# A change to a kernel

A Trainium2 kernel in raw Bass. Each change is traced through the code before it is run; then its result is given, and at the end why.

## The inputs

From the reference program:

~~~python
D_MODEL = 1024
BATCH = 1
SEQ = 2048
DEPTH = 1
EPS = 1e-6
HEAD_DIM = 64
GLA_HEADS = 4
GLA_DK = 48
GLA_DV = 96
GLA_WIDTH = GLA_HEADS * GLA_DV
GLA_GATE_RANK = 16
GLA_GATE_TEMP = 16.0
GLA_CHUNK = 64
LRU_WIDTH = 256
LRU_BLOCKS = 8
LRU_BLOCK = LRU_WIDTH // LRU_BLOCKS
LRU_C = 8.0
LRU_CONV = 4
SWA_HEADS = 6
SWA_WIDTH = SWA_HEADS * HEAD_DIM
DILATED_PATTERNS = ((128, 1), (512, 4), (2048, 16))
SWA_BLOCK = 128
ROPE_THETA = 500000.0
ROPE_DIM = HEAD_DIM // 4
MIX_WIDTH = GLA_WIDTH + LRU_WIDTH + SWA_WIDTH
FFN_DIM = 2816
FFN_CONV = 3
IN_SPLITS = (GLA_HEADS * GLA_DK, GLA_HEADS * GLA_DK, GLA_WIDTH, GLA_WIDTH, GLA_GATE_RANK,
             LRU_WIDTH, LRU_WIDTH, SWA_WIDTH, SWA_WIDTH, SWA_WIDTH)
IN_COLS = sum(IN_SPLITS)
kernel_name = 'hymba_style_gla_rglru_dilated_swa_trunk'
_drawn_inputs = setup_inputs
def setup_inputs(seed: int = 0) -> dict:
    key = jax.random.key(seed)
    ks = jax.random.split(key, 22)
    a0 = jax.random.uniform(ks[12], (DEPTH, LRU_WIDTH), jnp.float32, minval=0.9, maxval=0.999)
    a_base = a0 ** (1.0 / LRU_C)
    lru_lambda = jnp.log(a_base) - jnp.log1p(-a_base)
    return {
        'x': jax.random.normal(ks[0], (BATCH, SEQ, D_MODEL), jnp.float32),
        'norm_mix': _gain(ks[1], (DEPTH, D_MODEL)),
        'w_in': _normal(ks[2], (DEPTH, D_MODEL, IN_COLS), D_MODEL ** -0.5),
        'gla_w_gate': _normal(ks[3], (DEPTH, GLA_GATE_RANK, GLA_HEADS * GLA_DK), GLA_GATE_RANK ** -0.5),
        'gla_b_gate': _normal(ks[4], (DEPTH, GLA_HEADS * GLA_DK), 0.1),
        'gla_norm': _gain(ks[5], (DEPTH, GLA_DV)),
        'lru_conv_w': _normal(ks[6], (DEPTH, LRU_CONV, LRU_WIDTH), LRU_CONV ** -0.5),
        'lru_conv_b': _normal(ks[7], (DEPTH, LRU_WIDTH), 0.02),
        'lru_w_a': _normal(ks[8], (DEPTH, LRU_BLOCKS, LRU_BLOCK, LRU_BLOCK), LRU_BLOCK ** -0.5),
        'lru_b_a': _normal(ks[9], (DEPTH, LRU_WIDTH), 0.1),
        'lru_w_x': _normal(ks[10], (DEPTH, LRU_BLOCKS, LRU_BLOCK, LRU_BLOCK), LRU_BLOCK ** -0.5),
        'lru_b_x': _normal(ks[11], (DEPTH, LRU_WIDTH), 0.1),
        'lru_lambda': lru_lambda,
        'lru_norm': _gain(ks[13], (DEPTH, LRU_WIDTH)),
        'swa_norm': _gain(ks[14], (DEPTH, SWA_WIDTH)),
        'w_out': _normal(ks[15], (DEPTH, MIX_WIDTH, D_MODEL), MIX_WIDTH ** -0.5),
        'norm_ffn': _gain(ks[16], (DEPTH, D_MODEL)),
        'ffn_w_up': _normal(ks[17], (DEPTH, D_MODEL, 2 * FFN_DIM), D_MODEL ** -0.5),
        'ffn_conv_w': _normal(ks[18], (DEPTH, FFN_CONV, 2 * FFN_DIM), FFN_CONV ** -0.5),
        'ffn_conv_b': _normal(ks[19], (DEPTH, 2 * FFN_DIM), 0.02),
        'ffn_w_down': _normal(ks[20], (DEPTH, FFN_DIM, D_MODEL), FFN_DIM ** -0.5),
        'norm_final': _gain(ks[21], (D_MODEL,)),
    }
def setup_inputs(seed=0):
    import zlib
    import numpy as np
    out = dict(_drawn_inputs(seed))
    spreads = {}
    factors = {'gla_b_gate': 4.209, 'lru_b_a': 5.98, 'lru_b_x': 4.622, 'ffn_conv_b': 4.633}
    for name, (base, spread) in spreads.items():
        noise = np.random.default_rng([zlib.crc32(name.encode()), seed]).standard_normal(out[name].shape)
        drawn = base * np.exp(spread * noise) if base else spread * noise
        out[name] = __import__('jax').numpy.asarray(drawn.astype(out[name].dtype))
    for name, factor in factors.items():
        out[name] = (out[name] * factor).astype(out[name].dtype)
    return out
~~~

## The kernel

This version passes the check below. Parts that the changes do not touch are left out, as marked.

~~~python
from contextlib import ExitStack
import numpy as np
import concourse.bass as bass
from concourse import mybir
F32 = mybir.dt.float32
F32R = mybir.dt.float32r
BF16 = mybir.dt.bfloat16
ALU = mybir.AluOpType
ACT = mybir.ActivationFunctionType
AX = mybir.AxisListType
P = 128
D = 1024
KT = D // P
S = 2048
NB = 512
BLOCKS = S // NB
# ... lines 17 to 20 left out
GH = 4
# ... lines 22 to 24 left out
CH = 128
# ... lines 26 to 40 left out
STAGED_AT = FRONT_ORIGIN - 12288
X_RING = 3
QK_FIRST = FRONT_ORIGIN + 45088
ATTENTION_CONSTS = FRONT_ORIGIN + 61056
MASKED = 188416
LARGEST = float(np.finfo(np.float32).max)
HD = 64
# ... lines 48 to 51 left out
def product(pe, out, w_hi, w_lo, x_hi, x_lo, steps, x_ready=None, ready_before=0):
    n = len(w_hi)
    for k in steps:
# ... lines 55 to 58 left out
        last = pe.matmul(out, w_lo[k], x_hi[k], start=False, stop=(k == n - 1))
    return last
def three_passes(pe, out, w_hi, w_lo, x_hi, x_lo, first, last, resumed=False):
    pe.matmul(out, w_hi, x_hi, start=first, stop=False, skip_group_check=resumed)
    pe.matmul(out, w_hi, x_lo, start=False, stop=False, skip_group_check=resumed)
    return pe.matmul(out, w_lo, x_hi, start=False, stop=last, skip_group_check=resumed)
def mixer_front(nc, x_t, norm_gain, w_tiles, rope, proj_t, gate_w, gate_b, chunk_starts, causal, ident, gla_gain, lr_consts, lr_gate_w, mix_t,
                stored, first_in, qk_first, idb, ident_bf, mask, masks):
    with ExitStack() as ctx:
# ... lines 68 to 79 left out
        staged = nc.alloc_sbuf_tensor_at("ip_staged", [P, 2, NB], F32, offset=STAGED_AT)
# ... lines 81 to 108 left out
        scores = placed("gl_scores", [P, GH, CH], 25088)
# ... lines 110 to 211 left out
        scores_ready = sem("gl_scores_ready")
# ... lines 213 to 228 left out
        def blk(b):
            return slice(b * NB, (b + 1) * NB)
# ... lines 231 to 249 left out
        def _(sp):
# ... lines 251 to 268 left out
            def store(n):
# ... lines 270 to 272 left out
                elif is_rope(n):
# ... lines 274 to 276 left out
                sp.dma_start(proj_t[t][:, blk(b)], staged[:, n % 2, :]).then_inc(stored[n % 2], 16)
# ... lines 278 to 313 left out
            def gl_load_low(j):
                at = slice(j * CH, (j + 1) * CH)
# ... lines 316 to 319 left out
            def gl_load_qkv(j):
                at = slice(j * CH, (j + 1) * CH)
# ... lines 322 to 327 left out
            def gl_load_r(j):
                at = slice(j * CH, (j + 1) * CH)
# ... lines 330 to 338 left out
            def load_first_of_attention():
# ... lines 340 to 342 left out
                sp.dma_start(idb[:, :], ident_bf).then_inc(first_in, 16)
                sp.dma_start(mask[:, :, :], masks).then_inc(first_in, 16)
                for a, t in ((0, T_CQ), (1, T_CK)):
                    sp.dma_start(qk_first[:, a, :, :], proj_t[t:t + GROUPS, :, blk(0)].rearrange("g p s -> p g s")).then_inc(first_in, 16)
# ... lines 347 to 390 left out
        def _(pool):
            pool.wait_ge(gain_in, 16)
            def scale_weights(t):
# ... lines 394 to 398 left out
                pool.tensor_tensor(at, at, gain[:, :].unsqueeze(2).to_broadcast([P, KT, P]),
# ... lines 400 to 404 left out
            def rotate(n):
# ... lines 406 to 410 left out
                pool.tensor_tensor(staged[:, n % 2, :], staged[:, n % 2, :], tables[:, n % 2, 0, :], ALU.mult).then_inc(rp_cos, 1)
# ... lines 412 to 432 left out
        def _(act):
# ... lines 434 to 457 left out
            def curve(n):
                act.wait_ge(bank_free, 8 + n + 1)
                at = staged[:, n % 2, :]
# ... lines 461 to 614 left out
        def _(dve):
# ... lines 616 to 643 left out
            def drain(n):
                dve.wait_ge(product_done, n + 1)
                dve.wait_ge(stored[n % 2], 16 * (n // 2 + 1))
                at, bank, scale = staged[:, n % 2, :], banks[bank_of(n)][:, :], rstd[:, blk(place(n)[1])]
                if T_CQ <= place(n)[0] < T_CK:
                    dve.scalar_tensor_tensor(out=at, in0=bank, scalar=HD ** -0.5, in1=scale, op0=ALU.mult, op1=ALU.mult).then_inc(bank_free, 1)
                else:
                    dve.tensor_tensor(at, bank, scale, ALU.mult).then_inc(bank_free, 1)
            def turn_pairs(n):
# ... lines 653 to 655 left out
                elif ropes_up_to(n) == 1:
                    dve.wait_ge(lr_out_ready, LT * BLOCKS)
                dve.stream_shuffle(turned_pair[:, n % 2, :], staged[:, n % 2, :], ROTATE).then_inc(rp_turned, 1)
            def add_rotated(n):
                dve.wait_ge(rp_sin, ropes_up_to(n))
                dve.wait_ge(rp_cos, ropes_up_to(n))
                at = staged[:, n % 2, :]
# ... lines 663 to 709 left out
            def gl_zero():
                dve.memset(scores[:, :, :], 0.0).then_inc(gl_zeroed, 1)
# ... lines 712 to 716 left out
            def gl_decays(j):
# ... lines 718 to 727 left out
                mid = halves(cum[:, :, :])[:, :, 31:32].to_broadcast([P, 2 * GP, 64])
# ... lines 729 to 734 left out
                end = cum[:, :, CH - 1:CH].to_broadcast([P, GP, CH])
                dve.tensor_tensor(k_end[:, j % 2, :, :], end, cum[:, :, :], ALU.subtract).then_inc(ends_ready, 1)
                border = cum[:, :, 63:64].to_broadcast([P, GP, 64])
# ... lines 738 to 761 left out
            def gl_mask(j):
# ... lines 763 to 765 left out
                for b in range(2):
                    sc = scores[:, :, :].rearrange("p (m b) i -> p m b i", b=2)[:, :, b, :]
# ... lines 768 to 770 left out
                ins.then_inc(scores_ready, 1)
# ... lines 772 to 786 left out
            def gl_scale_outputs(j):
# ... lines 788 to 790 left out
                dve.tensor_tensor(o_n[:, :].rearrange("p (h v) -> p h v", v=DV), o_all[:, j % 4, :].rearrange("p (h v) -> p h v", v=DV),
                                  gl_rstd[:, j % 4, :].unsqueeze(2).to_broadcast([P, GH, DV]), ALU.mult).then_inc(o_n_ready, 1)
# ... lines 793 to 857 left out
        def _(pe):
# ... lines 859 to 875 left out
            def project(n, first, last):
                t, b = place(n)
                p = t % 2
                ins = product(pe, banks[bank_of(n)][:, :],
                              [w_hi[:, p, k, :] for k in range(KT)], [w_lo[:, p, k, :] for k in range(KT)],
                              [x_hi[:, k, blk(b)] for k in range(KT)], [x_lo[:, k, blk(b)] for k in range(KT)],
                              range(first, last), x_ready if n < FIRST and t == 0 else None, KT * b)
                if last == KT:
# ... lines 884 to 929 left out
            def gl_inner(j):
# ... lines 931 to 933 left out
                for h in range(GH):
                    m, b = h // 2, h % 2
                    rows = slice(64 * b, 64 * b + DK)
# ... lines 937 to 953 left out
            def gl_output(j, h):
                if h == 0:
                    pe.wait_ge(scores_ready, j + 1)
# ... lines 957 to 960 left out
                pe.matmul(out, scores[:, h, :], v_tok[:, h * DV:(h + 1) * DV], start=True, stop=False)
# ... lines 962 to 1006 left out
HEADS = 6
GROUPS = HEADS // 2
DILATIONS = (1, 4, 16)
SPAN = 128
TILES_0 = S // SPAN
DOUBLE = 8
FIRST_1 = TILES_0 + DOUBLE
TURNS = FIRST_1 + TILES_0
OW = HD + 1
ROW = HEADS * (OW + 1)
NEG = HEADS * OW
CW = HEADS * HD
# ... lines 1019 to 1021 left out
def attention_blocks():
# ... lines 1023 to 1027 left out
    for b in range(S // (DILATIONS[1] * SPAN)):
        for r in range(DILATIONS[1]):
            yield 1, r, b
def dilated_attention(nc, proj_t, ident, swa_gain, v_scratch, o_scratch, mix_t, w_down, s_t,
                      proj_stored, first_in, qk_first, idb, mask, w_slabs, w_loaded, w_first_loaded, mix_loaded, out_stored, w_raw, mix_in, w_first, mix_fifth, mix_even_hi):
    with ExitStack() as ctx:
# ... lines 1034 to 1040 left out
        qkv = sb("qkv", [P, 3, GROUPS, S])
        idf = sb("idf", [P, P])
        gain = sb("gain", [P, GROUPS])
        eps = sb("eps", [P, 1])
        q_s = sb("q_s", [P, 2, GROUPS, 2 * SPAN])
        k_s = sb("k_s", [P, 2, GROUPS, 2 * SPAN])
        v_tok = sb("v_tok", [P, V_RING, HEADS, OW])
        probs = sb("probs", [P, GROUPS, 4 * SPAN])
        probs_t = sb("probs_t", [P, GROUPS, 4 * SPAN])
# ... lines 1050 to 1058 left out
        out = sb("out", [P, 2, GROUPS, NB])
        w_sums = sb("w_sums", [P, W_RING, 4, OC * P])
        masked = nc.alloc_sbuf_tensor_at("at_masked", [P, GROUPS, 2, 2 * SPAN], F32, offset=MASKED)
        def bank(name, n=1):
            return ctx.enter_context(nc.psum_tensor("at_" + name, [P, n * NB], F32))
        s_pair = [bank(f"s{i}", 2)[:, :].rearrange("p (h k) -> p h k", h=2) for i in range(2)]
# ... lines 1065 to 1073 left out
        qk_in = [sem(f"qk_in{b}") for b in range(BLOCKS)]
        values_in = [sem(f"values_in{b}") for b in range(BLOCKS)]
        cleared = sem("cleared")
        q_staged = sem("q_staged")
        staged = sem("staged")
        scores_ready = sem("scores_ready")
        max_ready = sem("max_ready")
        probs_ready = sem("probs_ready")
# ... lines 1082 to 1109 left out
        def blk(b):
            return slice(b * NB, (b + 1) * NB)
        def double(j):
            return TILES_0 <= j < FIRST_1
        def tokens(a, j):
            pat, r, b = blocks[j]
            at = qkv[:, a, :, :]
            if pat == 2:
                return at.rearrange("p g (i c q) -> p g q c i", c=4, q=4)[:, :, r, 2 * b:2 * b + 2, :]
            dil = DILATIONS[pat]
            first = dil * SPAN * b + r
            return at[:, :, first:first + dil * (SPAN - 1) + 1:dil]
        def tokens_before(a, j):
            pat, r, b = blocks[j]
            dil = DILATIONS[pat]
            first = dil * SPAN * max(b - 1, 0) + r
            return qkv[:, a, :, first:first + dil * (SPAN - 1) + 1:dil]
        def rows_of(scratch, j):
            pat, r, b = blocks[j]
            if pat == 2:
                return scratch.rearrange("(i c q) w -> q i c w", c=4, q=4)[r, :, 2 * b:2 * b + 2, :]
            dil = DILATIONS[pat]
            first = dil * SPAN * b + r
            return scratch[first:first + dil * (SPAN - 1) + 1:dil, :].unsqueeze(1)
        def v_slot(j):
            return 2 * (j - TILES_0) % V_RING if double(j) else j % V_RING
        def v_half(j, half):
            pat, r, b = blocks[j]
            if pat == 2:
                return v_slot(j) + half
            if b == 0:
                return v_slot(j) if half == 0 else (v_slot(j) + V_RING - 1 if pat == 0 else v_slot(j) + 4) % V_RING
            return v_slot(j) if half else (j - (1 if pat == 0 else 4)) % V_RING
        def v_known(engine, j):
            if j < TILES_0:
                engine.wait_ge(v_ready, j + 1)
            elif double(j):
                engine.wait_ge(v_in[v_slot(j)], 16 * ((j - TILES_0) // 4 + 1))
            else:
                engine.wait_ge(v_in[v_slot(j)], 16 * ((j - FIRST_1) // V_RING + 1 + (2 if v_slot(j) % 2 == 0 else 0)))
        def parts(j):
            return 2 if double(j) else 1
        def first(j):
            return not double(j) and blocks[j][2] == 0
        def width(j):
            return SPAN if first(j) else 2 * SPAN
# ... lines 1156 to 1162 stand in the diff
            return weight[:, i % 2, which, 0:parts(i), :].unsqueeze(3).to_broadcast([P, parts(i), HEADS, OW])
        def sums_at(i):
            return o_sb[:, i % 2, 0:parts(i), 0:NEG]
        def rows_at(i):
            return rows[:, (i - TILES_0) % R_RING, 0:parts(i), 0:NEG]
        @block.sync
        def _(sp):
            def load_one(b, a, t, landed):
                sp.dma_start(qkv[:, a, :, blk(b)], proj_t[t:t + GROUPS, :, blk(b)].rearrange("g p s -> p g s")).then_inc(landed[b], 16)
            def store_sums(i):
                if i < TILES_0:
                    sp.wait_ge(o_taken, i + 1)
                    sp.wait_ge(neg_saved, i + 1)
                else:
                    sp.wait_ge(joined, i - TILES_0 + 1)
                sp.dma_start(rows_of(o_scratch[0 if i < TILES_0 else 1], i), o_sb[:, i % 2, 0:parts(i), :]).then_inc(stored[i % 2], 16)
            def store_values(b):
                sp.wait_ge(v_ready, b + 1)
                sp.dma_start(v_scratch[b * SPAN:(b + 1) * SPAN, :], v_tok[:, v_slot(b), :, :].rearrange("p h d -> p (h d)")).then_inc(v_stored, 16)
            def load_values(j):
                if j == TILES_0:
                    sp.wait_ge(v_stored, 16 * TILES_0)
                if double(j):
                    sp.wait_ge(o_done, min(TILES_0, 8 + 2 * (j - TILES_0) + 3) if j < TILES_0 + 4 else j - 4 + 1)
                elif j < FIRST_1 + V_RING:
                    sp.wait_ge(o_done, FIRST_1 - 4 + v_slot(j) // 2 + 1)
                else:
                    sp.wait_ge(o_done, j - 4 + 1)
                at = v_slot(j)
                sp.dma_start(v_tok[:, at:at + parts(j), :, :].rearrange("p c h d -> p c (h d)"), rows_of(v_scratch, j)).then_inc(v_in[at], 16)
            def load_rows(j):
                m = j - TILES_0
                if j < FIRST_1:
# ... lines 1196 to 1203 left out
                sp.dma_start(rows[:, m % R_RING, 0:parts(j), :], rows_of(o_scratch[0 if j < FIRST_1 else 1], j)).then_inc(rows_in[m % R_RING], 16)
# ... lines 1205 to 1230 left out
            for b in range(BLOCKS):
                load_one(b, 0, T_CQ, qk_in)
                load_one(b, 1, T_CK, qk_in)
                if b:
                    load_one(b, 2, T_CV, values_in)
            for j in range(TURNS):
# ... lines 1237 to 1251 left out
                if TILES_0 <= j and j + 2 < TURNS:
                    load_values(j + 2)
                if TILES_0 <= j - 2 < FIRST_1:
                    store_sums(j - 2)
                if TILES_0 <= j and j + 2 < TURNS:
                    load_rows(j + 2)
                if j >= FIRST_1 + 8 and (j - FIRST_1) % 4 == 0:
                    store_out((j - FIRST_1) // 4 - 2)
                if j + 3 == TURNS:
# ... lines 1261 to 1263 left out
            for p in range(2):
                sp.wait_ge(stored[p], 16 * FIRST_1 // 2)
        @block.gpsimd
        def _(pool):
            def stage(j):
                if j >= TILES_0 + 2:
                    pool.wait_ge(scores_ready, GROUPS * (j - 1))
                elif j == TILES_0:
                    for b in range(BLOCKS):
                        pool.wait_ge(qk_in[b], 32)
                if double(j):
                    for c in range(2):
                        pool.tensor_copy(k_s[:, j % 2, :, c * SPAN:(c + 1) * SPAN], tokens(1, j)[:, :, c, :]).then_inc(staged, 1)
                else:
                    pool.tensor_copy(k_s[:, j % 2, :, 0:SPAN], tokens_before(1, j)).then_inc(staged, 1)
                    pool.tensor_copy(k_s[:, j % 2, :, SPAN:2 * SPAN], tokens(1, j)).then_inc(staged, 1)
                    pool.tensor_copy(q_s[:, j % 2, :, 0:SPAN], tokens(0, j)).then_inc(staged, 1)
            def log_weights(i):
                m = i - TILES_0
                n = parts(i)
# ... lines 1284 to 1297 left out
            def make_diagonal(i):
                f = i - FIRST_1
# ... lines 1300 to 1303 left out
                    pool.wait_ge(turned_out, f - 1)
                pool.tensor_scalar(diagonal[:, i % 2, :], idf[:, :], ss[:, i % 2, :], None, ALU.mult).then_inc(diagonal_ready, 1)
            def sum_weights(i):
                pool.wait_ge(neg_saved, i + 3)
                pool.wait_ge(w_in[i % W_RING], 32 * (i // W_RING + 1))
                at = w_sums[:, i % W_RING, :, :]
                pool.tensor_tensor(at[:, 3, :], at[:, 2, :], at[:, 3, :], ALU.add).then_inc(w_summed, 1)
                pool.wait_ge(w_summed, 4 * i + 1)
                pool.tensor_tensor(at[:, 2, :], at[:, 0, :], at[:, 2, :], ALU.subtract).then_inc(w_summed, 1)
                pool.wait_ge(w_summed, 4 * i + 2)
                pool.tensor_tensor(at[:, 0, :], at[:, 3, :], at[:, 0, :], ALU.subtract).then_inc(w_summed, 1)
                pool.wait_ge(w_summed, 4 * i + 3)
                pool.tensor_tensor(at[:, 1, :], at[:, 1, :], at[:, 0, :], ALU.subtract).then_inc(w_summed, 1)
            pool.memset(v_tok[:, :, :, :], 1.0).then_inc(ones_set, 1)
            for i in range(KP):
                sum_weights(i)
            for j in range(TILES_0 - 1, TURNS + 4):
                if j + 1 < FIRST_1:
                    stage(j + 1)
                if TILES_0 <= j - 2 < TURNS:
                    weigh(j - 2)
                    join(j - 2)
                if FIRST_1 <= j - 3 < TURNS:
                    make_diagonal(j - 3)
                if FIRST_1 <= j + 1 < TURNS:
                    stage(j + 1)
                if TILES_0 <= j - 1 < TURNS:
                    log_weights(j - 1)
        def staged_after(j):
            return 2 * (j - TILES_0 + 1) if double(j) else 2 * DOUBLE + 3 * (j - FIRST_1 + 1)
# ... lines 1334 to 1340 stand in the diff
                for hh in range(2):
                    for c in range(parts(j)):
                        at = slice(2 * SPAN * hh + n * c, 2 * SPAN * hh + n * (c + 1))
                        negated = j >= FIRST_1
                        ins = act.activation(probs[:, g, at], (masked[:, g] if negated else scores_at(j, g))[:, hh, n * c:n * (c + 1)], ACT.Exp,
                                             bias=neg[:, j % 2, c, 2 * g + hh:2 * g + hh + 1], scale=-1.0 if negated else 1.0)
                ins.then_inc(probs_ready, 1)
            def turned_odd(i):
                act.wait_ge(pt_done, GROUPS * i + 2)
                if i:
                    act.wait_ge(o_done, i)
                act.activation(used(i, probs_t[:, 1, :]), used(i, t_bank[(i + 1) % 2][:, :]), ACT.Copy).then_inc(pt_odd, 1)
            def take_values(b):
                act.wait_ge(vt_done, b + 1)
                if b == 0:
                    act.wait_ge(ones_set, 1)
                if b >= V_RING:
                    act.wait_ge(o_done, b - V_RING + 2)
                    act.wait_ge(v_stored, 16 * (b - V_RING + 1))
                act.activation(v_tok[:, v_slot(b), :, 0:HD], v_bank[:, 0:CW].rearrange("p (h d) -> p h d", h=HEADS), ACT.Copy).then_inc(v_ready, 1)
            def stage_queries(j):
                if j == TILES_0:
                    for b in range(BLOCKS):
                        act.wait_ge(qk_in[b], 32)
                if j >= TILES_0 + 2:
                    act.wait_ge(scores_ready, GROUPS * (j - 1))
                act.activation(q_s[:, j % 2, :, :].rearrange("p g (c i) -> p g c i", c=2), tokens(0, j), ACT.Copy).then_inc(q_staged, 1)
            def weights(i):
                act.wait_ge(apart, 2 * (i - TILES_0 + 1))
                at = weight[:, i % 2, :, 0:parts(i), :]
                act.activation(at, at, ACT.Exp).then_inc(weight_ready, 1)
            def norm(i):
                f = i - FIRST_1
                act.wait_ge(o_f_ready, f + 1)
                if f >= 2:
                    act.wait_ge(diagonal_ready, f - 1)
                if f:
                    act.wait_ge(squared, f)
                act.activation(squares[:, :], o_f[:, i % 2, :], ACT.Square, accum_out=ss[:, i % 2, :]).then_inc(squared, 1)
                act.wait_ge(squared, f + 1)
                act.activation(ss[:, i % 2, :], ss[:, i % 2, :], ACT.Ln, bias=eps[:, :], scale=1.0 / CW).then_inc(ln_ready, 1)
                act.wait_ge(ln_ready, f + 1)
                act.activation(ss[:, i % 2, :], ss[:, i % 2, :], ACT.Exp, scale=-0.5).then_inc(rstd_ready, 1)
            act.preload_act_table_set("natural_log_exp_and_others")
            act.wait_ge(cleared, 1)
# ... lines 1386 to 1398 stand in the diff
                if j < TILES_0:
                    take_values(j)
                if TILES_0 <= j + 2 < FIRST_1:
                    stage_queries(j + 2)
                if FIRST_1 <= j - 2 < TURNS:
                    norm(j - 2)
                if j == TURNS:
                    act.wait_ge(w_first_loaded, 16)
                    act.activation(w_first[:, 0, :, :], w_raw[:, 0, :, 0:P], ACT.Copy).then_inc(first_hi_ready, 1)
                if j == TURNS + 1:
                    for k in range(4):
                        act.wait_ge(mix_loaded[k], 16)
                        act.activation(mix_even_hi[:, k, :], mix_in[:, k, :], ACT.Copy)
        @block.vector
# ... lines 1413 to 1419 stand in the diff
                    dve.wait_ge(apart, 2 * (j - 1 - TILES_0))
                at = scores_at(j, g)
                if double(j):
                    dve.tensor_reduce(neg[:, j % 2, :, 2 * g:2 * g + 2].rearrange("p c h -> p h c"), at.rearrange("p h (c k) -> p h c k", c=2),
                                      AX.X, ALU.max, negate=True).then_inc(max_ready, 1)
                elif j < FIRST_1:
                    dve.tensor_reduce(neg[:, j % 2, 0, 2 * g:2 * g + 2], at[:, :, 0:width(j)], AX.X, ALU.max, negate=True).then_inc(max_ready, 1)
                else:
                    dve.wait_ge(probs_ready, GROUPS * (j - 1) + g + 1)
                    for hh in range(2):
                        cols = slice(0, width(j))
                        ins = dve.tensor_tensor_reduce(masked[:, g, hh, cols], at[:, hh, cols], mask[:, 0 if first(j) else 1, cols], -1.0, LARGEST,
                                                       ALU.add, ALU.min, neg[:, j % 2, 0, 2 * g + hh:2 * g + hh + 1])
                    ins.then_inc(max_ready, 1)
            def turned_even(i, g):
                dve.wait_ge(pt_done, GROUPS * i + (g + 1))
                if i:
                    dve.wait_ge(o_done, i)
                dve.tensor_copy(used(i, probs_t[:, g, :]), used(i, t_bank[(i + g) % 2][:, :])).then_inc(pt_even, 1)
            def find_low(i):
                m, n = i - TILES_0, parts(i)
                dve.wait_ge(rows_in[m % R_RING], 16 * (m // R_RING + 1))
                dve.wait_ge(max_ready, GROUPS * (i + 1))
                dve.wait_ge(stored[i % 2], 16 * (min(i, FIRST_1) // 2))
                if m >= 2:
                    dve.wait_ge(apart, 2 * (m - 1))
                dve.tensor_tensor(o_sb[:, i % 2, 0:n, NEG:ROW], neg[:, i % 2, 0:n, :], rows[:, m % R_RING, 0:n, NEG:ROW], ALU.min
                                  ).then_inc(low_ready, 1)
            def take_sums(i):
                dve.wait_ge(o_done, i + 1)
                if i < TILES_0:
# ... lines 1451 to 1453 left out
                    dve.wait_ge(max_ready, GROUPS * (i + 1))
                    dve.tensor_copy(o_sb[:, i % 2, 0, NEG:ROW], neg[:, i % 2, 0, :]).then_inc(neg_saved, 1)
                else:
                    dve.wait_ge(weight_ready, i - TILES_0 + 1)
                    if i >= FIRST_1 + 2:
                        dve.wait_ge(o_f_ready, i - FIRST_1 - 1)
                    else:
                        dve.wait_ge(stored[i % 2], 16 * (i // 2))
                    dve.tensor_tensor(per_head(sums_at(i)), per_head(o_pair[:, 0:parts(i), 0:NEG]), weight_of(i, 0), ALU.mult).then_inc(o_taken, 1)
            def take_outputs(i):
                f = i - FIRST_1
                b, r = f // 4, f % 4
                dve.wait_ge(turned_out, f + 1)
                if f == 0:
                    dve.wait_ge(gain_in, 16)
                if r == 0 and b >= 2:
                    dve.wait_ge(out_stored[b % 2], 16 * (b // 2))
                dve.tensor_tensor(out[:, b % 2, :, r::4], v_bank[:, 0:CW].rearrange("p (g i) -> p g i", g=GROUPS),
                                  gain[:, :].unsqueeze(2).to_broadcast([P, GROUPS, SPAN]), ALU.mult).then_inc(out_ready, 1)
            def normalise(i):
                f = i - FIRST_1
                dve.wait_ge(joined, i - TILES_0 + 1)
                if f:
                    dve.wait_ge(o_f_ready, f)
                total = per_head(sums_at(i))[:, 0, :, :]
                dve.reciprocal(inverse[:, :, :], total[:, :, HD:OW]).then_inc(inverted, 1)
                dve.wait_ge(inverted, f + 1)
                if f >= 2:
                    dve.wait_ge(squared, f - 1)
                    dve.wait_ge(turned_out, f - 1)
                dve.tensor_tensor(o_f[:, i % 2, :].rearrange("p (h d) -> p h d", d=HD), total[:, :, 0:HD],
                                  inverse[:, :, :].to_broadcast([P, HEADS, HD]), ALU.mult).then_inc(o_f_ready, 1)
# ... lines 1486 to 1495 stand in the diff
                    dve.wait_ge(first_hi_ready, 1)
                    dve.tensor_tensor(w_first[:, 1, :, :], w_raw[:, 0, :, 0:P], w_first[:, 0, :, :].bitcast(F32), ALU.subtract)
                if 0 <= j - 1 < TURNS:
                    turned_even(j - 1, 2)
                if FIRST_1 <= j - 4:
                    take_outputs(j - 4)
                if j < TURNS:
                    maxima(j, 2)
                if TILES_0 <= j - 1 < TURNS:
                    find_low(j - 1)
                if 0 <= j - 1 < TURNS:
                    take_sums(j - 1)
        @block.tensor
        def _(pe):
            pe.wait_ge(first_in, 64)
            def turn_values(b):
                if b % 4 == 0:
                    pe.wait_ge(values_in[b // 4], 16)
                if b == 0:
                    pe.wait_ge(consts_in, 16)
                if b:
                    pe.wait_ge(v_ready, b)
# ... lines 1518 to 1556 stand in the diff
                    pe.wait_ge(pt_even, 2 * i + 1)
                elif i:
                    pe.wait_ge(pt_odd, i) if g == 0 else pe.wait_ge(pt_even, 2 * i)
                for c in range(0, 4, 2 if first(i) else 1):
                    ins = pe.transpose(t_bank[(i + g) % 2][:, c * SPAN:(c + 1) * SPAN], probs[:, g, c * SPAN:(c + 1) * SPAN], idf[:, :])
                ins.then_inc(pt_done, 1)
            def sums(i, g):
                if g == 1:
                    pe.wait_ge(pt_odd, i + 1)
                else:
                    pe.wait_ge(pt_even, 2 * i + (1 if g == 0 else 2))
                if g == 0:
                    v_known(pe, i)
                    if i:
                        pe.wait_ge(o_taken, i)
                    if i == TILES_0:
                        pe.wait_ge(v_ready, TILES_0)
                for hh in range(2):
                    h = 2 * g + hh
                    for half in range(1 if first(i) else 2):
                        to = o_pair[:, half if double(i) else 0, h * OW:(h + 1) * OW]
                        at = slice((2 * hh + half) * SPAN, (2 * hh + half + 1) * SPAN)
                        ins = pe.matmul(to, probs_t[:, g, at], v_tok[:, v_half(i, half), h, :], start=half == 0 or double(i),
                                        stop=half == 1 or double(i) or first(i))
                if g == GROUPS - 1:
                    ins.then_inc(o_done, 1)
            def turn_outputs(i):
                f = i - FIRST_1
                pe.wait_ge(diagonal_ready, f + 1)
                if f:
                    pe.wait_ge(out_ready, f)
                else:
                    pe.wait_ge(o_taken, FIRST_1)
                for g in range(GROUPS):
                    ins = pe.matmul(v_bank[:, g * SPAN:(g + 1) * SPAN], o_f[:, i % 2, g * SPAN:(g + 1) * SPAN], diagonal[:, i % 2, :],
                                    start=True, stop=True)
                ins.then_inc(turned_out, 1)
# ... lines 1594 to 1614 stand in the diff
                    sums(j - 1, 2)
def shape_constants():
    def bf16_bits(v):
        return (np.ascontiguousarray(v).view(np.uint32) >> 16).astype(np.uint16)
    rot = HD // 4
    inv = (np.float32(500000.0) ** (-np.arange(0, rot, 2, dtype=np.float32) / np.float32(rot))).astype(np.float32)
    angle = np.arange(S, dtype=np.float32)[None, :] * inv[:, None]
    rope = np.zeros((P, 2, S), np.float32)
    rope[:, 0] = 1.0
    for head in range(2):
        lo = slice(head * HD, head * HD + rot // 2)
        hi = slice(head * HD + rot // 2, head * HD + rot)
        rope[lo, 0] = rope[hi, 0] = np.cos(angle)
        rope[lo, 1], rope[hi, 1] = -np.sin(angle), np.sin(angle)
    q = np.arange(SPAN)[:, None]
    k = np.arange(SPAN)[None, :]
    masks = np.full((P, 3, 2 * SPAN), -1e30, np.float32)
    masks[:, 0, :SPAN] = np.where(k <= q, 0.0, -1e30)
    masks[:, 1, :SPAN] = np.where(k >= q, 0.0, -1e30)
    masks[:, 1, SPAN:] = np.where(k <= q, 0.0, -1e30)
    masks[:, 2, :SPAN] = masks[:, 2, SPAN:] = np.where(k <= q, 0.0, -1e30)
    ident = np.eye(P, dtype=np.float32)
    return {"rope": rope, "masks": bf16_bits(masks), "ident": ident,
            "ident_bf": bf16_bits(ident)}
FFN = 2816
PAIRS = FFN // P
OUT_SLABS = KT // 2
HALVES = 2
HALF = S // HALVES
# ... lines 1644 to 1653 left out
def output_projection(nc, block, used, mix_t, x_t, w_slabs, norm_gain, rstd, x2_t, h_t, origin, w_loaded, mix_loaded, out_stored,
                      w_raw, mix_in, w_first, mix_fifth, mix_even,
                      x2_stored, h_in, slab_in, slabs, h_raw, h_lo, h_hi, slab, slab_sums, slot, squares, total):
    with ExitStack() as ctx:
# ... lines 1658 to 1701 left out
        def blk(b):
            return slice(b * NB, (b + 1) * NB)
# ... lines 1704 to 1776 left out
        def _(act):
# ... lines 1778 to 1780 left out
            def weights_high(n):
                act.wait_ge(w_loaded[n % 2], 16 * (n // 2 + 1))
                to = slice(n * 2 * P, (n + 1) * 2 * P if n else P)
                act.activation(w_hi[:, :, to], w_raw[:, n % 2, :, :] if n else w_raw[:, 0, :, 0:P], ACT.Copy).then_inc(w_hi_ready, 1)
# ... lines 1785 to 1854 left out
        def _(dve):
            dve.memset(ones[:, :], 1.0).then_inc(consts_ready, 1)
            dve.memset(eps[:, :], EPS).then_inc(consts_ready, 1)
            def second_low():
                dve.wait_ge(second_hi_ready, 1)
                at = slice(P, 2 * P)
                dve.tensor_tensor(w_lo[:, :, at], w_raw[:, 0, :, P:], w_hi[:, :, at].bitcast(F32), ALU.subtract).then_inc(second_ready, 1)
            def weights_low(n):
                dve.wait_ge(w_hi_ready, n + 1)
                at = slice(n * 2 * P, (n + 1) * 2 * P if n else P)
# ... lines 1865 to 1889 left out
            def combine(o, k):
# ... lines 1891 to 1896 left out
                elif o == T3:
                    dve.wait_ge(t_ready, k + 1)
                    ins = dve.tensor_tensor(second[:, k, :], second[:, KH + k, :], second[:, k, :], ALU.subtract)
                elif o == T2:
# ... lines 1901 to 1934 left out
        def _(pe):
# ... lines 1936 to 1953 left out
            for b in range(BLOCKS):
                if b:
                    pe.wait_ge(mix_ready, KT * (b + 1))
                for m in range(KT):
# ... lines 1958 to 1966 left out
                    cols = slice(m * P, (m + 1) * P)
# ... lines 1968 to 1974 left out
def conv_ffn(nc, block, used, op_product_done, op_added, op_first_low_ready, op_slab_summed, op_summed, op_square_ready, x2_t, h_t, slabs, w_down, conv, gains, rstd, a_t, s_t, t_t, out_t, origin, x2_stored, h_in, slab_in,
             b_raw, b_lo, b_hi_first, raw, s12, ring_first, op_squares, op_total):
    with ExitStack() as ctx:
# ... lines 1978 to 2061 left out
        X, Y, Z, SUM = (0, 5), (1, 6), (2, 7), (4, 3)
# ... lines 2063 to 2105 left out
        def blk(b):
            return slice(b * NB, (b + 1) * NB)
        def in_half(half, b):
            return slice(half * HALF + b * NB, half * HALF + (b + 1) * NB)
# ... lines 2110 to 2121 left out
        def _(sp):
# ... lines 2123 to 2138 left out
            def store_t(half, g):
                i, I = g // 2, KP * half + g // 2
                at = slice(half * NB, (half + 1) * NB)
# ... lines 2142 to 2219 left out
        def _(pool):
            def combine_b(o):
                for k in range(KH):
# ... lines 2223 to 2225 left out
                    elif o == T2:
# ... lines 2227 to 2229 left out
                    elif o == T4:
# ... lines 2231 to 2305 left out
            for half in range(HALVES):
# ... lines 2307 to 2309 left out
                for g in range(PAIRS):
# ... lines 2311 to 2324 left out
                    elif g + 1 < PAIRS:
# ... lines 2326 to 2342 left out
        def _(act):
            def high_b(half, i):
# ... lines 2345 to 2347 left out
                elif o in NORM_AT:
# ... lines 2349 to 2354 left out
            def high_w(half, m):
# ... lines 2356 to 2363 left out
                elif half:
# ... lines 2365 to 2404 left out
            def high_step(half, n):
# ... lines 2406 to 2411 left out
                for i, to in enumerate((act_slot(half, n), weight_slot(half, n))):
                    act.activation(ring[to][:, 0, :], raw_at(half, n, i), ACT.Copy).then_inc(d_hi_ready, 1)
# ... lines 2414 to 2418 left out
            def square(half, t):
# ... lines 2420 to 2424 left out
                elif n >= 2:
# ... lines 2426 to 2520 left out
        def _(dve):
# ... lines 2522 to 2546 left out
            def move(half, g, q):
# ... lines 2548 to 2560 left out
                elif q == 1:
                    ins = dve.tensor_tensor(out, banks[Y[g % 2]][:, :], e[:, 2, :], ALU.add)
                elif q == 2:
# ... lines 2564 to 2567 left out
            def convolve(half, g, a):
# ... lines 2569 to 2572 left out
                elif g == 0:
# ... lines 2574 to 2587 left out
            def low_step(half, n):
                N = STEPS * half + n
                for i, to in enumerate((act_slot(half, n), weight_slot(half, n))):
                    dve.wait_ge(d_hi_ready, 2 * N + i + 1)
                    dve.tensor_tensor(ring[to][:, 1, :], raw_at(half, n, i), ring[to][:, 0, :].bitcast(F32),
                                      ALU.subtract).then_inc(d_lo_ready, 1)
            def drain(half, d):
# ... lines 2595 to 2597 left out
                for i in range(OC):
                    if d in (1, 2, 5):
                        dve.wait_ge(e_added, 3 * OC * half + OC * {1: 0, 2: 1, 5: 2}[d] + i + 1)
                    elif d in (3, 4):
# ... lines 2602 to 2670 left out
        def _(pe):
            def multiply(half, m):
# ... lines 2673 to 2683 left out
                elif name == "A01":
                    if G >= 2:
                        pe.wait_ge(moved, 4 * (G - 2) + 1)
                elif name == "S1":
                    if G >= 2:
                        pe.wait_ge(moved, 4 * (G - 2) + 4)
                elif name == "S4":
# ... lines 2691 to 2695 left out
                for k in range(KH):
                    if g == 0:
                        pe.wait_ge(b_lo_ready, 28 * half + 4 * HI_AT[o] + k + 1)
                    cols = slice(k * P, (k + 1) * P)
# ... lines 2700 to 2702 left out
            def down(half, n):
# ... lines 2704 to 2706 left out
                last = PAIRS * (half + 1) - 1
                pe.wait_ge(d_lo_ready, 2 * (N + 1))
                acts, weights = act_slot(half, n), weight_slot(half, n)
                for o in range(OC):
                    if i == 0 and q in (0, 2):
                        pe.wait_ge(moved, 4 * last + (0 if q == 0 else 4))
                        if half:
                            pe.wait_ge(std_ready, HB)
                    elif i == 0 and q == 1:
                        pe.wait_ge(e_down_ready, OC * half + o + 1)
                    elif i == 0:
                        pe.wait_ge(drained, OC * (GROUPS_OF_DRAINS * half + q - 3) + o + 1)
                    cols = slice(o * P, (o + 1) * P)
# ... lines 2720 to 2758 left out
def program(nc, t, out_t):
# ... lines 2760 to 2781 left out
    qk_first = nc.alloc_sbuf_tensor_at("at_qk_first", [P, 2, GROUPS, NB], F32, offset=QK_FIRST)
    idb = nc.alloc_sbuf_tensor_at("at_idb", [P, P], BF16, offset=ATTENTION_CONSTS)
    mask = nc.alloc_sbuf_tensor_at("at_mask", [P, 3, 2 * SPAN], BF16, offset=ATTENTION_CONSTS + 256)
# ... lines 2785 to 2796 left out
    with ExitStack() as ctx:
        ctx.enter_context(nc.sbuf_tensor("pad_to_1k", [P, 224], F32))
        mixer_front(nc, t["x_t"], t["norm_mix"], t["w_in"], t["rope"], proj_t, t["gla_w_gate"], t["gla_b_gate"], t["starts"], t["causal"], t["ident"],
                    t["gla_norm"], t["lru"], t["lru_w"], mix_t,
                    proj_stored, first_in, qk_first, idb, t["ident_bf"].bitcast(BF16), mask, t["masks"].bitcast(BF16))
        dilated_attention(nc, proj_t, t["ident"], t["swa_norm"], v_scratch, o_scratch, mix_t, t["w_down"], s_t,
                          proj_stored, first_in, qk_first, idb, mask,
# ... lines 2804 to 2816 left out
def kernel(**inputs):
# ... lines 2818 to 2824 left out
    sizes = (GH * DK, GH * DK, AW, AW, RANK, LW, LW, HEADS * HD, HEADS * HD, HEADS * HD)
# ... lines 2826 to 2859 left out
~~~

## The check

Each version is built for the chip and then run in the instruction-level simulator with its race detector on. The run must end, and the outputs must be finite and agree with the reference within bounds. A version can fail by a data race, a semaphore race, a deadlock, NaN or inf, wrong values, a read of memory that it has not written, or a refusal by the build. The simulator fills memory that was never written with NaN and refuses most reads of bytes that still belong to an earlier tile.

## Change 1, to the kernel above

~~~diff
--- before.py
+++ after.py
@@ -1156,7 +1156,8 @@
         def used(j, turned):
             return turned.rearrange("p (h k) -> p h k", h=2)[:, :, 0:width(j)]
         def scores_at(j, g):
-            return s_pair[(GROUPS * j + g) % 2][:, :, 0:2 * SPAN]
+            at = g % 2 * 2 * SPAN
+            return s_pair[g // 2][:, :, at:at + 2 * SPAN]
         def per_head(x):
             return x.rearrange("p c (h d) -> p c h d", d=OW)
         def weight_of(i, which):
@@ -1334,7 +1335,7 @@
         @block.scalar
         def _(act):
             def exps(j, g):
-                act.wait_ge(max_ready, GROUPS * j + (g + 1))
+                act.wait_ge(max_ready, GROUPS * j + (g + 1 if j >= FIRST_1 else max(2, g + 1)))
                 if j:
                     act.wait_ge(pt_done, GROUPS * j + (g - 2))
                 n = width(j) // parts(j)
@@ -1386,13 +1387,10 @@
             for j in range(TURNS + 5):
                 if j < TURNS:
                     exps(j, 0)
-                if j < FIRST_1:
-                    exps(j, 1)
                 if 0 <= j - 1 < TURNS:
                     turned_odd(j - 1)
-                if FIRST_1 <= j < TURNS:
+                if j < TURNS:
                     exps(j, 1)
-                if j < TURNS:
                     exps(j, 2)
                 if TILES_0 <= j - 1 < TURNS:
                     weights(j - 1)
@@ -1413,7 +1411,7 @@
         def _(dve):
             dve.memset(eps[:, :], EPS).then_inc(cleared, 1)
             def maxima(j, g):
-                dve.wait_ge(scores_ready, GROUPS * j + (g + 1))
+                dve.wait_ge(scores_ready, GROUPS * j + max(2, g + 1))
                 if g == 0 and 2 <= j < TILES_0 + 2:
                     dve.wait_ge(neg_saved, j - 1)
                 elif g == 0 and j >= 2:
@@ -1486,10 +1484,9 @@
             for j in range(TURNS + 4):
                 if j < TURNS:
                     maxima(j, 0)
+                    maxima(j, 1)
                 if 0 <= j - 1 < TURNS:
                     turned_even(j - 1, 0)
-                if j < TURNS:
-                    maxima(j, 1)
                 if FIRST_1 <= j - 2 < TURNS:
                     normalise(j - 2)
                 if j == TURNS + 1:
@@ -1518,39 +1515,42 @@
                 for g in range(GROUPS):
                     ins = pe.transpose(v_bank[:, g * SPAN:(g + 1) * SPAN], qkv[:, 2, g, b * SPAN:(b + 1) * SPAN], idf[:, :])
                 ins.then_inc(vt_done, 1)
-            def scores(j, g):
+            def scores(j):
                 pat, r, b = blocks[j]
-                if g == 0:
-                    if pat == 0:
-                        if b == 4:
-                            pe.wait_ge(qk_in[0], 32)
-                        if b and b % 4 == 0:
-                            pe.wait_ge(qk_in[b // 4], 32)
-                    else:
-                        pe.wait_ge(staged, staged_after(j))
-                        if double(j):
-                            pe.wait_ge(q_staged, j - TILES_0 + 1)
-                if GROUPS * j + g >= GROUPS * FIRST_1 + 2:
-                    pe.wait_ge(max_ready, GROUPS * j + g - 1)
-                elif GROUPS * j + g >= 2:
-                    pe.wait_ge(probs_ready, GROUPS * j + g - 1)
-                at = mask[:, 2 if double(j) else 1 if b else 0, :]
-                to = scores_at(j, g)
+                if pat == 0:
+                    if b == 4:
+                        pe.wait_ge(qk_in[0], 32)
+                    if b and b % 4 == 0:
+                        pe.wait_ge(qk_in[b // 4], 32)
+                else:
+                    pe.wait_ge(staged, staged_after(j))
+                    if double(j):
+                        pe.wait_ge(q_staged, j - TILES_0 + 1)
+                if j > FIRST_1:
+                    pe.wait_ge(max_ready, GROUPS * j)
+                elif j:
+                    pe.wait_ge(probs_ready, GROUPS * j)
                 if j < FIRST_1:
+                    at = mask[:, 2 if double(j) else 1 if b else 0, :]
                     for hh in range(2):
-                        pe.matmul(to[:, hh, 0:width(j)], idb[:, :], at[:, 0:width(j)], start=True, stop=False)
-                n = width(j) // parts(j)
-                for c in range(parts(j)):
+                        pe.matmul(s_pair[0][:, hh, :].rearrange("p (s k) -> p s k", s=2), idb[:, :], at.unsqueeze(1).to_broadcast([P, 2, 2 * SPAN]),
+                                  start=True, stop=True)
                     for hh in range(2):
-                        heads = slice(HD * hh, HD * (hh + 1))
-                        if pat == 0:
-                            q = (qk_first if b < 4 else qkv)[heads, 0, g, b * SPAN:(b + 1) * SPAN]
-                            k = (qk_first if b < 4 else qkv)[heads, 1, g, max(b - 1, 0) * SPAN:(b + 1) * SPAN]
-                        else:
-                            q = q_s[heads, j % 2, g, c * SPAN:(c + 1) * SPAN]
-                            k = k_s[heads, j % 2, g, n * c:n * (c + 1)]
-                        ins = pe.matmul(to[:, hh, n * c:n * (c + 1)], q, k, start=j >= FIRST_1, stop=c == parts(j) - 1)
-                ins.then_inc(scores_ready, 1)
+                        pe.matmul(scores_at(j, 2)[:, hh, :], idb[:, :], at, start=True, stop=True)
+                k_n = width(j) // parts(j)
+                for g in range(GROUPS):
+                    to = scores_at(j, g)
+                    for c in range(parts(j)):
+                        for hh in range(2):
+                            heads = slice(HD * hh, HD * (hh + 1))
+                            if pat == 0:
+                                q = (qk_first if b < 4 else qkv)[heads, 0, g, b * SPAN:(b + 1) * SPAN]
+                                k = (qk_first if b < 4 else qkv)[heads, 1, g, max(b - 1, 0) * SPAN:(b + 1) * SPAN]
+                            else:
+                                q = q_s[heads, j % 2, g, c * SPAN:(c + 1) * SPAN]
+                                k = k_s[heads, j % 2, g, k_n * c:k_n * (c + 1)]
+                            ins = pe.matmul(to[:, hh, k_n * c:k_n * (c + 1)], q, k, start=j >= FIRST_1, stop=True, skip_group_check=j < FIRST_1)
+                    ins.then_inc(scores_ready, 1)
             def turn_probs(i, g):
                 pe.wait_ge(probs_ready, GROUPS * i + (g + 1))
                 if g == 2:
@@ -1594,21 +1594,16 @@
             for j in range(TURNS + 4):
                 now, last = j < TURNS, 0 <= j - 1 < TURNS
                 if now:
-                    scores(j, 0)
+                    scores(j)
                 if last:
                     turn_probs(j - 1, 0)
-                if now:
-                    scores(j, 1)
+                    turn_probs(j - 1, 1)
+                if j < TILES_0:
+                    turn_values(j)
                 if last:
-                    turn_probs(j - 1, 1)
                     sums(j - 1, 0)
                     turn_probs(j - 1, 2)
-                if now:
-                    scores(j, 2)
-                if last:
                     sums(j - 1, 1)
-                if j < TILES_0:
-                    turn_values(j)
                 if FIRST_1 <= j - 3 < TURNS:
                     turn_outputs(j - 3)
                 if last:
~~~

### Trace

1. Hunks in order.
 - `scores_at`: groups 0 and 1 go to `s_pair[0]`, columns 0:256 and 256:512. Group 2 goes to `s_pair[1]`, columns 0:256. Each pair is two banks, one per `hh`.
 - `exps`: for j < FIRST_1 the `max_ready` wait is 3j + max(2, g+1).
 - ACT loop: `exps(j,1)` always comes after `turned_odd(j-1)`.
 - `maxima`: the wait is `scores_ready` >= 3j + max(2, g+1).
 - DVE loop: `maxima(j,1)` moves before `turned_even(j-1,0)`.
 - `scores(j)` does all three groups. One wait guards them, the mask is laid over whole banks, and products accumulate with `skip_group_check`.
 - PE loop: one `scores(j)`, then `turn_probs` 0 and 1, `turn_values`, `sums` 0, `turn_probs` 2, `sums` 1.

2. Layout. `bank("s…", 2)` is 1024 fp32, viewed as h=2 of 512. Call the banks S0 and S1 (pair 0), S2 and S3 (pair 1). Group 0 is S0/S1 columns 0:256, group 1 is S0/S1 columns 256:512, group 2 is S2/S3 columns 0:256. All accesses stay in bounds, and each matmul stays in one bank because `hh` selects the bank.

3. Do groups sharing a bank destroy each other's accumulation? For j < FIRST_1 the mask matmul runs `start=True` over all 512 columns of S0, then of S1, then over 256 columns of S2 and S3. After that every product has `start=False`. The Trainium skill's PSUM page says a start clears bits over the bank and sets them on the written columns, and that a later matmul without it adds where the bit is set. No start comes between the mask and the products. Group 1's products therefore add to mask plus nothing, as do group 0's. Had the mask been laid per group with a start, group 1 would only have had to follow group 0 complete. The sums hold.

4. For j >= FIRST_1 each product is `start=True, stop=True`, with `parts(j)` = 1, so one matmul fills each slice. Group 1's start clears S0's bits but not group 0's data, and nothing accumulates later. Group 0's values survive.

5. Mask operand. `mask[:, x, :]` is [P,256], then [P,1,256], broadcast to [P,2,256]. The output is `(s k)` with s=2, also [P,2,256]: 512 moving columns, within one bank. bf16 identity and bf16 mask are paired as before. For j=0, columns 128:256 now get -1e30 from mask 0, which `masks = np.full(...)` fills. `width(0)` = 128, so nobody reads them. For doubles, index 2 repeats the causal mask in both halves, and products go to columns 128c. Shapes match.

6. Group check: the mask ends with `stop=True`, and the later `start=False` products pass `skip_group_check=True` exactly for j < FIRST_1. For later turns each is its own closed group. The same keyword is used in `three_passes`.

7. PE tiles: `hh`=0 contracts partitions 0:64 into S0 or S2, and `hh`=1 contracts 64:128 into S1 or S3. Two different 64-row tiles never write one bank. The mask matmul (128 rows) precedes them in the same bank, as it did before the change.

8. Can PE write a bank that DVE reads? Group 1 writes S0/S1 while `maxima(j,0)` could read them. That wait is now 3j+2, reached only when group 1's last matmul has completed, and matmuls complete in program order. Group 2 then writes S2/S3 only. `maxima(j,2)` waits for 3j+3. Closed by `max(2, g+1)` in `maxima`.

9. ACT against DVE on S0/S1: `exps(j,0)` waits for `max_ready` 3j+2, so both maxima reads are over. `exps(j,2)` waits for 3j+3. For j >= FIRST_1 ACT reads `masked` in SBUF, so the weaker wait g+1 is enough.

10. Reuse by the next turn. For j=1, `probs_ready` >= 3 means all exps of turn 0 are done, and each of those followed its maxima. At j=FIRST_1=24 the wait is `probs_ready` >= 72, and turn 23 was read from PSUM by ACT. At j=25 it is `max_ready` >= 75: turn 24 was read from PSUM by DVE alone. At j=39 it is 117. Every reader is covered.

11. Does a weaker wait expose `neg` or `masked`? `maxima(25,0)` writes `neg` slot 1, read by `exps(23,…)`. It waits for `probs_ready` >= 73, beyond turn 23's 72. `masked[:, g]` is guarded by 3(j-1)+g+1. For j <= 24 `scores_ready` implies all exps of j-1. The `neg_saved` and `apart` waits remain at g=0, ahead of group 1.

12. `probs` and `t_bank`. `exps(j,g)` waits for `pt_done` >= 3(j-1)+g+1, which is `turn_probs(j-1,g)`. The `pt_done` order is still 0,1,2. Bank (i+g)%2: g=0 follows `pt_odd` >= i, g=1 follows `pt_even` >= 2i, g=2 follows `pt_even` >= 2i+1. Moving `turn_probs(·,1)` up alters none of this.

13. Deadlock, first trips. PE iteration 0: `scores(0)`, `turn_values(0)`. DVE: maxima 0,1,2. ACT: exps 0,1,2, then `take_values(0)`. PE iteration 1: `scores(1)` needs `probs_ready` 3, available. `turn_probs(0,0)` and `(0,1)` have their inputs. `turn_values(1)` needs `v_ready` 1, from ACT iteration 0. `sums(0,0)` needs `pt_even` 1: DVE `turned_even(0,0)` after maxima(1,0) and (1,1), whose scores are already out. `turn_probs(0,2)` needs the same. `sums(0,1)` needs `pt_odd` 1: ACT `turned_odd(0)` after `exps(1,0)`, needing `max_ready` 5 and `pt_done` 1, both reachable. `exps(1,2)` needs `pt_done` 3, which follows.

14. Middle, j=16: `scores(16)` needs `staged` 2, `q_staged` 1 (ACT iteration 14), and `probs_ready` 48. `exps(15,2)` needs `maxima(15,2)`, after `turned_even(14,2)`, whose transpose is in PE iteration 15. No wait points to PE iteration 16.

15. Late, j=30: `maxima(30,1)`, now earlier, needs `probs_ready` 89, `exps(29,1)`. That needs `pt_done` 86, from PE iteration 29. `scores(30)` needs `max_ready` 90: `maxima(29,2)` after `take_outputs(25)`, needing `turn_outputs(25)` from PE iteration 28. `normalise(28)` waits for `joined`, which depends on turn 28's sums in PE iteration 29. `turn_outputs(27)` in iteration 30 needs `out_ready` 3, `take_outputs(26)`, behind `turned_even(29,2)`; PE has already issued `turn_probs(29,2)`. Tail j=40..43: no scores or maxima, same order. No cycle appears. Parts of the Pool and SP waits are left out, but the printed ones use completed turns.

16. `turn_values` before sums: does `v_bank` collide? Its allocation is left out. The wait `i == TILES_0: v_ready` suggests that it shares the second half of `o_pair`, and turns below 16 use half 0 only. The `v_ready >= b` wait stays inside `turn_values`. At b=8, if the ring is 8, `take_values` needs `o_done` 2, long past.

17. Staging counts: `stage(j)` waits for 3(j-1), all of turn j-2, still one increment per group. Removed waits for `qk_in`, `staged`, and `q_staged` reappear at the head of `scores`.

18. Forecast: no fault found. The riskiest access is two groups in one bank pair, read by DVE and ACT while PE runs. It is closed by `max(2, g+1)` in both waits and the full-turn wait before `scores`. The remaining doubt is how the builder takes the broadcast moving operand and the unseen lines. A pass is expected.

Verdict before the run: it passes the check (chance of passing: 88 in 100).

### Result

The version passed the check.

## Why change 1 passed

A near version failed with a data race:

~~~text
PsumBankConflict: PSUM bank conflict (core 0): DVE READ(at_s0) and the earlier PE WRITE(at_s0) both use PSUM bank 0, partitions 0-31, and nothing orders them: the earlier instruction is PE instruction #2789 and engine DVE is only synchronized with PE instructions through #2786.
Prior Instruction I-9438 :  PE Matmult out=[dt.float32@at_s0_set+256:[[1024, 128], [1, 128]]] in=[dt.float32@at_qk_first_57_set+2560:[[3072, 64], [1, 128]], dt.float32@at_qk_first_57_set+1024:[[3072, 64], [1, 128]]] start_tensor_calc=False stop_tensor_calc=True tile_size=(64, 128) tile_position=(0, 0) 
[cut]
~~~

From that version to this one (the hunks that bear on the fault; 2 others are left out):

~~~diff
--- before.py
+++ after.py
@@ -1157,7 +1157,6 @@
             return turned.rearrange("p (h k) -> p h k", h=2)[:, :, 0:width(j)]
         def scores_at(j, g):
-            n = GROUPS * j + g
-            at = n // 2 % 2 * 2 * SPAN
-            return s_pair[n % 2][:, :, at:at + 2 * SPAN]
+            at = g % 2 * 2 * SPAN
+            return s_pair[g // 2][:, :, at:at + 2 * SPAN]
         def per_head(x):
             return x.rearrange("p c (h d) -> p c h d", d=OW)
@@ -1337,5 +1336,5 @@
         def _(act):
             def exps(j, g):
-                act.wait_ge(max_ready, GROUPS * j + (g + 1))
+                act.wait_ge(max_ready, GROUPS * j + (g + 1 if j >= FIRST_1 else max(2, g + 1)))
                 if j:
                     act.wait_ge(pt_done, GROUPS * j + (g - 2))
@@ -1416,5 +1412,5 @@
             dve.memset(eps[:, :], EPS).then_inc(cleared, 1)
             def maxima(j, g):
-                dve.wait_ge(scores_ready, GROUPS * j + (g + 1))
+                dve.wait_ge(scores_ready, GROUPS * j + max(2, g + 1))
                 if g == 0 and 2 <= j < TILES_0 + 2:
                     dve.wait_ge(neg_saved, j - 1)
@@ -1532,15 +1527,15 @@
                     if double(j):
                         pe.wait_ge(q_staged, j - TILES_0 + 1)
-                if n - 2 >= GROUPS * FIRST_1:
-                    pe.wait_ge(max_ready, n - 1)
+                if j > FIRST_1:
+                    pe.wait_ge(max_ready, GROUPS * j)
                 elif j:
-                    pe.wait_ge(probs_ready, n - 1)
+                    pe.wait_ge(probs_ready, GROUPS * j)
                 if j < FIRST_1:
                     at = mask[:, 2 if double(j) else 1 if b else 0, :]
                     for hh in range(2):
-                        pe.matmul(s_pair[n % 2][:, hh, :].rearrange("p (s k) -> p s k", s=2), idb[:, :], at.unsqueeze(1).to_broadcast([P, 2, 2 * SPAN]),
+                        pe.matmul(s_pair[0][:, hh, :].rearrange("p (s k) -> p s k", s=2), idb[:, :], at.unsqueeze(1).to_broadcast([P, 2, 2 * SPAN]),
                                   start=True, stop=True)
                     for hh in range(2):
-                        pe.matmul(scores_at(j, 1)[:, hh, :], idb[:, :], at, start=True, stop=True)
+                        pe.matmul(scores_at(j, 2)[:, hh, :], idb[:, :], at, start=True, stop=True)
                 k_n = width(j) // parts(j)
                 for g in range(GROUPS):
~~~

It could most easily have broken where groups share banks. In every turn PE writes group 1 into the bank pair of group 0, which DVE, and below `FIRST_1` also ACT, could be reading if the waits were weaker.

The near version alternated pairs by `n = GROUPS * j + g`, so groups 0 and 2 of one turn shared banks, while `maxima` waited only for `GROUPS * j + (g + 1)`. The message names a PE write to `at_s0_set+256`. Its operands start at 2560 and 1024 in `qk_first`, which is group 2, block 0, with `tile_position=(0, 0)`: turn 0, head half 0. DVE was synchronized through #2786. Counting two products a group back from #2789, that is the end of group 0, so the reader is likely `maxima(0, 0)` after `scores_ready` 1.

Here groups 0 and 1 share `s_pair[0]`, group 2 has `s_pair[1]`, and `max(2, g + 1)` holds `maxima` until group 1's products are done. The same term in `exps` keeps ACT off those banks until `maxima(j, 1)` has read them. `probs_ready` or `max_ready` at `GROUPS * j` guards the next turn.

The rule is in the message and in the Trainium skill's PSUM page: two engines may not use one bank and quadrant at once, even at disjoint columns.

On a chip. No chip run of this version is shown, and a pass in the simulator leaves that open.

The trace in hindsight. The forecast was right. Steps 8 to 10 decided it: `scores_ready` at 3j+2, `max_ready` at 3j+2, and the full-turn wait before `scores`. They recount correctly, including 72, 75 and 117. Step 16 rests on the left-out placement of `v_bank` and on a guessed ring of 8. The result settles, for the build and simulator only, the doubt of step 18 about the broadcast moving operand, and shows no deadlock or reported race from the unseen lines.

To carry over. When several PSUM groups are packed into one bank and quadrant, check that every reader on another engine waits for each write to that bank in the turn, or that the later write waits for the reader, and that two reading engines are ordered as well, whatever columns they use.
